# A change to a kernel

A Trainium2 kernel in raw Bass. Each change is traced through the code before it is run; then its result is given, and at the end why.

## The inputs

From the reference program:

~~~python
D_MODEL = 2048
BATCH = 1
SEQ = 1024
DEPTH = 1
DEC_BATCH = 8
DEC_SEQ = 8
PAST_LEN = 8192
PAGE_SIZE = 128
HEAD = 64
D_R = D_MODEL // 2
H_R = D_R // HEAD
R_W = 64
R_A = 64
D_SHIFT = 3 * D_R + R_W + R_A
CHUNK = 128
D_G = D_MODEL // 2
N_GROUPS = 8
GW = D_G // N_GROUPS
N_IN = D_SHIFT + D_R + 3 * D_G + 2 * D_MODEL
RMS_EPS = 1e-6
LN_EPS = 1e-5
GN_EPS = 64e-5
kernel_name = "rwkv7_chunk_sgu_gated_hybrid_step"
_drawn_inputs = setup_inputs
def setup_inputs(seed: int = 0) -> dict:
    key = jax.random.key(seed)
    ks = jax.random.split(key, 32)
    nrm = lambda k, shape, s: jax.random.normal(k, shape, jnp.float32) * s
    return {
        "x_prompt": nrm(ks[0], (BATCH, SEQ, D_MODEL), 1.0),
        "x_sample": nrm(ks[1], (DEC_BATCH, DEC_SEQ, D_MODEL), 1.0),
        "state_wkv": nrm(ks[2], (DEPTH, DEC_BATCH, H_R, HEAD, HEAD), 0.3),
        "state_shift": nrm(ks[3], (DEPTH, DEC_BATCH, 1, D_SHIFT), 1.0),
        "norm_g": 1.0 + nrm(ks[4], (DEPTH, D_MODEL), 0.05),
        "w_in": nrm(ks[5], (DEPTH, D_MODEL, N_IN), D_MODEL ** -0.5),
        "shift_mu": jax.random.uniform(ks[6], (DEPTH, D_SHIFT), jnp.float32, 0.1, 0.9),
        "w0": nrm(ks[7], (DEPTH, D_R), 0.5),
        "w2": nrm(ks[8], (DEPTH, R_W, D_R), 0.5 * R_W ** -0.5),
        "a0": nrm(ks[9], (DEPTH, D_R), 0.1),
        "a2": nrm(ks[10], (DEPTH, R_A, D_R), R_A ** -0.5),
        "k_k": 0.85 + nrm(ks[11], (DEPTH, D_R), 0.05),
        "k_a": 1.0 + nrm(ks[12], (DEPTH, D_R), 0.05),
        "r_k": nrm(ks[13], (DEPTH, H_R, HEAD), 0.1),
        "lnx_g": 1.0 + nrm(ks[14], (DEPTH, D_R), 0.05),
        "lnx_b": nrm(ks[15], (DEPTH, D_R), 0.02),
        "sgu_ln_g": 1.0 + nrm(ks[16], (DEPTH, D_G), 0.05),
        "sgu_ln_b": nrm(ks[17], (DEPTH, D_G), 0.02),
        "sgu_w": nrm(ks[18], (DEPTH, N_GROUPS, CHUNK, CHUNK), CHUNK ** -0.5),
        "sgu_b": 1.0 + nrm(ks[19], (DEPTH, N_GROUPS, CHUNK), 0.1),
        "w_proj_a": nrm(ks[20], (DEPTH, D_R, D_MODEL), D_R ** -0.5),
        "w_proj_b": nrm(ks[21], (DEPTH, D_G, D_MODEL), D_G ** -0.5),
        "w_out": nrm(ks[22], (DEPTH, D_MODEL, D_MODEL), D_MODEL ** -0.5),
        "final_norm_g": 1.0 + nrm(ks[23], (D_MODEL,), 0.05),
    }
def setup_inputs(seed=0):
    import zlib
    import numpy as np
    out = dict(_drawn_inputs(seed))
    spreads = {}
    factors = {'k_k': 4.522, 'lnx_g': 3.905, 'lnx_b': 8.0, 'sgu_ln_b': 2.882}
    for name, (base, spread) in spreads.items():
        noise = np.random.default_rng([zlib.crc32(name.encode()), seed]).standard_normal(out[name].shape)
        drawn = base * np.exp(spread * noise) if base else spread * noise
        out[name] = __import__('jax').numpy.asarray(drawn.astype(out[name].dtype))
    for name, factor in factors.items():
        out[name] = (out[name] * factor).astype(out[name].dtype)
    return out
~~~

## The kernel

This version passes the check below. Parts that the changes do not touch are left out, as marked.

~~~python
from contextlib import ExitStack
import concourse.bass as bass
from concourse import mybir
P = 128
D_MODEL, D_R, D_G = 2048, 1024, 1024
KT = D_MODEL // P
KH = D_R // P
HEAD = 64
PAIRS = D_R // P
PROMPT, BATCH, STEPS = 1024, 8, 8
SAMPLE = BATCH * STEPS
TOK = PROMPT + SAMPLE
# ... lines 13 to 17 left out
CH = 64
NCHUNK = PROMPT // CH
Q = 128
T_R, T_K, T_V, T_LR, T_GR = 0, 8, 16, 24, 25
T_U, T_VG, T_GG, T_GA, T_GB, NTILE = 33, 41, 49, 57, 73, 89
N_SHIFT = 25
BASE = 16
LEVELS = (16, 32)
# ... lines 26 to 31 stand in the diff
NHALF = 2
NSTEP = NHALF * (NCHUNK + 1)
NFRONT = T_U
# ... lines 35 to 41 stand in the diff
    row, col = np.arange(P)[:, None], np.arange(P)[None, :]
    tok, c = row % HEAD, np.arange(CH)[None, :]
    same_head = row // HEAD == col // HEAD
    same_seq = tok // STEPS == c // STEPS
# ... lines 46 to 52 stand in the diff
        "reset": np.broadcast_to(np.arange(HP * CH) % CH != 0, (P, HP * CH)),
        "sample_reset": np.broadcast_to(np.arange(HP * CH) % STEPS != 0, (P, HP * CH)),
        "rmask": tok // STEPS == np.arange(BATCH)[None, :],
    }
    for b in LEVELS:
        blk = np.arange(CH // 2)[None, :] // b
        t[f"lmask{b}"] = (tok >= 2 * b * blk + b) & (tok < 2 * b * (blk + 1))
    return np.concatenate([t[n].astype(np.float32).reshape(P, w) for n, w in TABLES.items()], 1)
def after(engine, sem, n):
    if not isinstance(n, int) or n > 0:
        engine.wait_ge(sem, n)
class Scope:
# ... lines 65 to 67 left out
    def sb(self, name, shape, dt=F32):
        return self.stack.enter_context(self.nc.sbuf_tensor(name, shape, dt))
    def ps(self, name, shape):
        return self.stack.enter_context(self.nc.psum_tensor(name, shape, F32))
    def sem(self, name):
        self.sems.append(self.nc.alloc_semaphore(name))
        return self.sems[-1]
# ... lines 75 to 77 left out
class Shared:
    def __init__(self, nc, sc, a, yT, sT):
        sem = sc.sem
        self.nc, self.w_in, self.w_proj, self.w_out = nc, a["w_in"], a["w_proj"], a["w_out"]
        self.xT, self.yT, self.sT = a["xT"], yT, sT
        two = lambda name, dt: [sc.sb(f"{name}{s}", [P, KT * P], dt) for s in range(2)]
        self.raw, self.wh, self.wl = two("w_raw", F32), two("w_hi", F32R), two("w_lo", F32R)
        self.xh, self.xl = sc.sb("x_hi", [P, KT, PW], F32R), sc.sb("x_lo", [P, KT, PW], F32R)
        self.ring_sb = sc.sb("x_ring", [P, 4 * PW])
        self.ring = [self.ring_sb[:, n * PW:(n + 1) * PW] for n in range(4)]
        self.rstd, self.g_sb = sc.sb("rstd", [P, TP]), sc.sb("norm_g_sb", [P, KT])
# ... lines 89 to 107 left out
    def high(self, act, n):
# ... lines 109 to 111 left out
        self.nc.scalar.activation(self.wh[s][:, :], self.raw[s][:, :], ACT.Copy).then_inc(self.hi_ready, 1)
    def low(self, dve, n):
        s = n % 2
        dve.wait_ge(self.hi_ready, n)
        dve.tensor_tensor(self.wl[s][:, :], self.raw[s][:, :], self.wh[s][:, :].bitcast(F32), SUB).then_inc(self.lo_ready, 1)
# ... lines 117 to 121 left out
    def x_high(self, act, q, k):
# ... lines 123 to 125 left out
        if q < NPIECE:
            self.nc.scalar.activation(self.xh[:, k, w], self.ring[k % 4][:, w], ACT.Copy,
                                      scale=self.g_sb[:, k:k + 1]).then_inc(self.xh_ready, 1)
# ... lines 129 to 141 left out
def phase_front(nc, sh, norm_g, mu, shiftT, z, shift_out):
    with ExitStack() as stack:
# ... lines 144 to 149 left out
        eps, ones = sc.sb("fr_eps", [P, 1]), sc.sb("fr_ones", [P, P])
# ... lines 151 to 174 left out
        quarter = lambda j: slice(j * KT * P // 4, (j + 1) * KT * P // 4)
        early = lambda ap: ap[:, 0:2 * PW].rearrange("p (c n) -> p c n", c=2)
        late = lambda ap: ap[:, 2 * PW:TP]
        with nc.Block() as block:
# ... lines 179 to 204 left out
            def _(act):
# ... lines 206 to 213 left out
                for n in range(KT):
                    act.wait_ge(x_loaded[n % R], 16 * (n // R + 1))
                    scale = g_sb[:, n:n + 1]
# ... lines 217 to 252 left out
            def _(dve):
# ... lines 254 to 267 left out
                for n in range(KT):
                    dve.wait_ge(xh_ready, n + 1)
                    scale = g_sb[:, n:n + 1]
# ... lines 271 to 319 left out
            def _(pe):
                pe.wait_ge(const_ready, 1)
                def products(s, k):
                    for w, x0, x12 in ((sh.wh, sh.xh, xh2), (sh.wh, sh.xl, xl2), (sh.wl, sh.xh, xh2)):
                        for c, (at, n) in enumerate(PIECES):
                            moving = x12[:, k, at - PW:at - PW + n] if c else x0[:, k, :]
                            mm = pe.matmul(acc[s][:, c, 0:n], w[s][:, k * P:(k + 1) * P], moving,
# ... lines 327 to 352 left out
class Stream:
# ... lines 354 to 358 left out
    TAIL = slice(2 * Q, 2 * Q + SAMPLE)
    def __init__(self, nc, sc, sh, a, z, sT, y_stored, slots):
        W, sem, G = self.W, sc.sem, self.G
        self.nc, self.sh, self.z, self.sT, self.y_stored = nc, sh, z, sT, y_stored
# ... lines 363 to 370 left out
        self.gate = sc.sb("st_gate", [P, W])
# ... lines 372 to 377 left out
        self.vsum, self.rs, self.mixed_sb = sc.sb("sgu_vsum", [P, W]), sc.sb("sgu_rs", [P, W]), sc.sb("sgu_mixed_sb", [P, W])
        self.sq = self.vt = two("sgu_vt", [P, W])
        self.lnp = sc.sb("sgu_ln", [P, 2, G])
        self.ones, self.ln_eps = sc.sb("sgu_ones", [P, P]), sc.sb("sgu_eps", [P, 1])
        self.sgu_loaded, self.w8_loaded, self.sgu_ready = sem("sgu_loaded"), sem("sgu_w8_loaded"), sem("sgu_ready")
        self.vsum_ready, self.mean_done, self.vc_ready = sem("vsum_ready"), sem("sgu_mean_done"), sem("vc_ready")
# ... lines 384 to 588 left out
    def apply_gate(self, dve, u):
        w, n = self.width(u), self.pairs(u)
        gate, out = self.gate[:, w], self.stage[u % 2][:, w]
# ... lines 592 to 610 left out
    def tensor_mixing(self, pe, u):
# ... lines 612 to 614 left out
        if at == self.MEAN:
            pe.wait_ge(self.evacuated, u)
            pe.wait_ge(self.vsum_ready, (q + 1) * (self.G - 1))
            pe.matmul(out[:, w], self.ones[:, :], self.vsum[:, w], start=True, stop=True).then_inc(self.mean_done, 1)
        if at == self.VAR:
            pe.wait_ge(self.evacuated, u)
            pe.wait_ge(self.vsq_added, (q + 1) * (self.G - 1))
            pe.matmul(out[:, w], self.ones[:, :], self.vsum[:, w], start=True, stop=True).then_inc(self.vsq_summed, 1)
        if n is not None and at % 2 == 0:
            pe.wait_ge(self.evacuated, u)
            pe.wait_ge(self.vn_ready, q * self.G + n + 1)
            for j in range(chunks):
                mm = pe.transpose(out[:, c(j)], self.vn[:, n, c(j)], self.ident)
            if q == self.LAST:
                mm = pe.transpose(out[0:SAMPLE, c(2)], self.vn[:, n, self.TAIL], self.ident)
            mm.then_inc(self.turn_done, 1)
        if n is not None and at % 2 == 1:
# ... lines 632 to 635 left out
            for j in range(chunks):
                mm = pe.matmul(out[:, c(j)], self.vt[n % 2][:, c(j)], self.wm[:, n, :], start=True, stop=True)
            if q == self.LAST:
                mm = pe.matmul(out[:, self.TAIL], self.vt[n % 2][0:SAMPLE, c(2)], self.w8[:, n, :], start=True, stop=True)
            mm.then_inc(self.mix_done, 1)
# ... lines 641 to 650 left out
    def tensor_slot(self, pe, j):
        sh = self.sh
        for t in self.steps(j):
# ... lines 654 to 665 left out
            for wt, x in ((sh.wh, sh.xh), (sh.wl, sh.xh), (sh.wh, sh.xl)):
                mm = pe.matmul(self.acc[s][:, w], wt[n][:, k * P:(k + 1) * P], x[:, k, w],
                               start=(k == 0 and wt is sh.wh and x is sh.xh), stop=(k == KT - 1 and x is sh.xl))
                if wt is sh.wl and self.renews(u) and k == KT - 1:
                    mm.then_inc(sh.x_used, 1)
            if k == KT - 1:
                mm.then_inc(sh.group_done, 1)
            elif self.renews(u):
                mm.then_inc(sh.x_used, 1)
def phase_mix(nc, sh, a, z, inv_a, inv_t, yT, sT):
    with ExitStack() as stack:
        sc = Scope(nc, stack)
        sb, sem = sc.sb, sc.sem
        K = 5
        J = CH // BASE
        LANES = 2 * HP * J
        FIRST, LAST = -1, NSTEP + 1
        y_stored = sem("y_stored")
        gm = Stream(nc, sc, sh, a, z, sT, y_stored, (LAST - FIRST + 1) * K)
        H2 = slice(0, HEAD), slice(HEAD, P)
        two = lambda name, shape: [sb(f"{name}{n}", shape) for n in range(2)]
        big = lambda name: sb(name, [P, HP, CH])
        zrk, zlr = two("zrk", [P, 2, HP, CH]), two("zlr", [P, CH])
        v_pad = two("v_pad", [P, HP, 2 * CH])
        lr = sb("lr", [HEAD, CH])
        swa, cum = sb("swa", [P, 2, HP, CH]), big("cum")
# ... lines 692 to 698 stand in the diff
        A_AT, R_AT = (1, 0), (0, 1)
        m = two("m", [P, HP, 2, 2, CH])
        at, t, tt = two("at", [P, HP, CH]), big("t"), two("tt", [P, HP, CH])
        pl = [big(f"p{b}") for b in LEVELS]
        blocks = sb("blocks", [LANES, 2, BASE, BASE])
        grown, upper = blocks[:, 0, :, :], blocks[:, 1, :, :]
        outer = sb("outer", [LANES, BASE, BASE])
        bkt, zz = two("bkt", [P, HP, P]), two("zz", [P, HP, P])
# ... lines 707 to 719 stand in the diff
        lrw, lrb, par_sb = sb("lrw", [P, D_R]), sb("lrb", [P, 2, PAIRS]), sb("par_sb", [P, 5, PAIRS])
        NST = BATCH * HP * HEAD
        sts = [ap.rearrange("p (b u c) -> p b u c", b=BATCH, u=HP) for ap in (gm.early[:, 0:NST], gm.constants[:, :])]
        xr = sb("xr", [P, HP, 2, CH])
        zmask = [gm.early[:, NST + n * HP * P:NST + (n + 1) * HP * P].rearrange("p (u c) -> p u c", u=HP) for n in range(2)]
        gm.ident = ident[:, :]
        bank = [sc.ps(f"bank{n}", [P, 512]) for n in range(6)]
        E0, E1, L0, L1, B0, B1 = range(6)
        EE, LL, BB = (E0, E1), (L0, L1), (B0, B1)
        LO, HI = slice(0, HP * CH), slice(HP * CH, 2 * HP * CH)
        by4 = lambda n: bank[n][:, :].rearrange("p (u c) -> p u c", u=HP)
        quarter = lambda n, side: bank[n][:, side].rearrange("p (u c) -> p u c", u=HP)
# ... lines 732 to 734 left out
        lr_ready, wa_done, wab_ready, sig_ready = sem("lr_ready"), sem("wa_done"), sem("wab_ready"), sem("sig_ready")
# ... lines 736 to 742 left out
        m_done, m_ready, at_ready = sem("m_done"), sem("m_ready"), sem("at_ready")
        bkw_ready, bkt_done, bkt_ready = sem("bkw_ready"), sem("bkt_done"), sem("bkt_ready")
        at_stored, at_taken, inv_stored = sem("at_stored"), sem("at_taken"), sem("inv_stored")
        inv_zeroed, t_loaded, outer_ready = sem("inv_zeroed"), sem("t_loaded"), sem("outer_ready")
        step_ready, upper_ready, lp_done, lp_ready = sem("step_ready"), sem("upper_ready"), sem("lp_done"), sem("lp_ready")
# ... lines 748 to 755 stand in the diff
        NL = len(LEVELS)
        S0 = 2 * NCHUNK
        flat = lambda ap: ap.rearrange("p u c -> p (u c)")
        chunk = lambda i: i // 2
        half = lambda i: i % 2
        pb = lambda buffers, i: buffers[i % 2]
        is_sample = lambda i: i >= S0
        pairs = lambda i: slice(HP * half(i), HP * half(i) + HP)
        par = lambda n, i: par_sb[:, n, pairs(i)].unsqueeze(2).broadcast_to([P, HP, CH])
        levels = lambda i: 0 if is_sample(i) else NL
        level_at = lambda i: min(i, S0) * NL
        grown_at = lambda i: min(i, S0) * (NL - 1)
        states_at = lambda i: min(i, S0) + max(i - S0, 0) * BATCH
        tokens = lambda i, at=0: slice(at + chunk(i) * CH, at + chunk(i) * CH + CH)
# ... lines 770 to 773 left out
        def low_half(n, part):
            return bank[n][:, part * HP * CH // 2:(part + 1) * HP * CH // 2].rearrange("p (u c) -> p u c", u=HP)
        def compact(n, part, b):
            return low_half(n, part).rearrange("p u (n b) -> p u n b", b=b)
        def s_load(sp, i):
# ... lines 779 to 785 left out
            sp.dma_start(v_pad[s][:, :, CH:2 * CH], z[T_V + f:T_V + f + HP, :, tokens(i, ZO)].rearrange("n p c -> p n c")
# ... lines 787 to 793 left out
        def s_store(sp, i):
            f = HP * half(i)
            sp.wait_ge(yo_ready, i + 1)
            sp.dma_start(yT[f:f + HP, :, tokens(i)].rearrange("n p c -> p n c"), yo[:, :, :]).then_inc(y_stored, 16)
# ... lines 798 to 806 left out
        def s_states(sp, i):
            f = half(i)
            sp.wait_ge(st_ready, states_at(i + 1))
# ... lines 810 to 815 left out
        def a_tanh(act, e):
            have_z(act, e)
            after(act, wa_done, 2 * e)
            nc.scalar.activation(lr[:, :], zlr[e % 2][0:HEAD, :], ACT.Tanh).then_inc(lr_ready, 1)
        def t_lowrank(pe, e):
# ... lines 821 to 824 left out
            for u in range(HP):
                w = slice((HP * half(e) + u) * P, (HP * half(e) + u + 1) * P)
                for j, moving in ((0, lr[:, :]), (1, zlr[e % 2][H2[1], :])):
                    mm = pe.matmul(quarter((E0, L0)[j], LO)[:, u, :], lrw[H2[j], w], moving, start=True, stop=True)
                    if u == HP - 1:
                        mm.then_inc(wa_done, 1)
        def v_bias(dve, e):
            for j in range(2):
                dve.wait_ge(wa_done, 2 * e + j + 1)
                dve.tensor_tensor(swa[:, j, :, :], quarter((E0, L0)[j], LO),
                                  lrb[:, j, pairs(e)].unsqueeze(2).broadcast_to([P, HP, CH]), ADD).then_inc(wab_ready, 1)
        def a_sigmoids(act, e):
            act.wait_ge(wab_ready, 2 * e + 2)
            nc.scalar.activation(swa[:, :, :, :], swa[:, :, :, :], ACT.Sigmoid).then_inc(sig_ready, 1)
        def v_scan(dve, e):
            dve.wait_ge(sig_ready, e + 1)
            dve.tensor_tensor_scan(flat(cum[:, :, :]), resets[is_sample(e)], flat(sw), 0.0, MUL, ADD).then_inc(cum_ready, 1)
        def v_k(dve, e):
            have_z(dve, e)
            after(dve, k_ready, e)
            dve.scalar_tensor_tensor(k2[:, :, :], sa, -1.0, par(1, e), ADD, MUL).then_inc(t1_ready, 1)
            dve.wait_ge(t1_ready, e + 1)
            dve.scalar_tensor_tensor(k2[:, :, :], k2[:, :, :], 1.0, k_of(e), ADD, MUL).then_inc(k2_ready, 1)
        def p_kk(pool, e):
# ... lines 849 to 851 left out
            pool.tensor_tensor(kk[:, :, :], k_of(e), par(0, e), MUL).then_inc(kkr_ready, 1)
        def p_cum1(pool, e):
            pool.wait_ge(cum_ready, e + 1)
            pool.tensor_tensor(sw, cum[:, :, :], sw, SUB).then_inc(cum1_ready, 1)
        def p_rk(pool, e):
            pool.wait_ge(k2_ready, e + 1)
            after(pool, bonus_done, e)
            pool.tensor_tensor(rk[:, :, :], r_of(e), k2[:, :, :], MUL).then_inc(rk_ready, 1)
            pool.wait_ge(rk_ready, e + 1)
            pool.tensor_tensor(rk[:, :, :], rk[:, :, :], par(2, e), MUL).then_inc(rkp_ready, 1)
        def p_k(pool, e):
            pool.wait_ge(exp_ready, 3 * e + 2)
            after(pool, m_done, 2 * e)
            pool.tensor_tensor(bk[:, :, 1, :], k2[:, :, :], en[:, :, :], MUL).then_inc(k_ready, 1)
        def a_exps(act, e):
# ... lines 867 to 869 left out
            nc.scalar.activation(ep[:, :, :], cum[:, :, :], ACT.Exp, scale=-DECAY).then_inc(exp_ready, 1)
            nc.scalar.activation(en[:, :, :], cum[:, :, :], ACT.Exp, scale=DECAY).then_inc(exp_ready, 1)
        def a_before(act, e):
            act.wait_ge(cum1_ready, e + 1)
            nc.scalar.activation(em[:, :, :], sw, ACT.Exp, scale=-DECAY).then_inc(exp_ready, 1)
# ... lines 875 to 877 left out
        def t_sumsq(pe, e):
            pe.wait_ge(sq_ready, e + 1)
            pe.wait_ge(wab_ready, 2 * e + 2)
            pe.matmul(bank[L0][:, LO], ones[:, :], flat(sq[:, :, :]), start=True, stop=True).then_inc(ss_done, 1)
        def a_norm(act, e):
            act.wait_ge(ss_done, e + 1)
            after(act, kk_ready, e)
            nc.scalar.activation(rn[:, :, :], quarter(L0, LO), ACT.Sqrt).then_inc(nrm_ready, 1)
        def p_clamp(pool, e):
            pool.wait_ge(nrm_ready, e + 1)
            pool.tensor_scalar(rn[:, :, :], rn[:, :, :], 1e-12, None, ALU.max).then_inc(clamp_ready, 1)
        def v_norm(dve, e):
            dve.wait_ge(clamp_ready, e + 1)
            dve.reciprocal(rn[:, :, :], rn[:, :, :]).then_inc(rn_ready, 1)
        def t_bonus(pe, e):
            pe.wait_ge(rkp_ready, e + 1)
            pe.wait_ge(wab_ready, 2 * e + 2)
            pe.matmul(bank[E0][:, LO], ones[:, :], flat(rk[:, :, :]), start=True, stop=True).then_inc(bonus_done, 1)
        def v_kk(dve, e):
            dve.wait_ge(rn_ready, e + 1)
            dve.tensor_tensor(kk[:, :, :], kk[:, :, :], rn[:, :, :], MUL).then_inc(kk_ready, 1)
            dve.wait_ge(kk_ready, e + 1)
            dve.tensor_tensor(bsa[:, :, :], kk[:, :, :], sa, MUL).then_inc(bsa_ready, 1)
        def v_a(dve, e):
            dve.wait_ge(exp_ready, 3 * e + 3)
            after(dve, y_done, e - 1)
            dve.scalar_tensor_tensor(pb(ar, e)[:, :, 1, :], kk[:, :, :], -1.0, em[:, :, :], MUL, MUL).then_inc(ar_ready, 1)
        def v_r(dve, e):
            for h in range(2):
                dve.tensor_tensor(pb(ar, e)[H2[h], :, 2 * h, :], r_of(e)[H2[h], :, :], ep[H2[h], :, :],
                                  MUL).then_inc(ar_ready, 1)
        def v_b(dve, e):
            dve.wait_ge(bonus_done, e + 1)
            after(dve, bonus_ready, e)
            dve.tensor_tensor(bv[:, :, :], quarter(E0, LO), v_of(e), MUL).then_inc(bv_ready, 1)
            dve.wait_ge(bsa_ready, e + 1)
            after(dve, bkw_ready, 2 * e)
            after(dve, m_done, 2 * e)
            dve.tensor_tensor(bk[:, :, 0, :], bsa[:, :, :], en[:, :, :], MUL).then_inc(b_ready, 1)
        def t_values(pe, c):
            have_z(pe, c)
            pe.wait_ge(bv_ready, c + 1)
            for u in range(HP):
                mm = pe.transpose(by4(E0)[:, u, :], pb(v_pad, c)[:, u, :], ident[:, :])
            mm.then_inc(vt_done, 1)
        def a_values(act, c):
            act.wait_ge(vt_done, c + 1)
            after(act, s_done, states_at(c - 1))
            nc.scalar.activation(pb(zz, c)[:, :, :], by4(E0), ACT.Copy).then_inc(zv_ready, 1)
        def t_m(pe, c):
# ... lines 928 to 932 left out
            for u in range(HP):
                for h in range(2):
                    mm = pe.matmul(by4(LL[h])[:, u, :], bk[H2[h], u, :, :].rearrange("p j c -> p (j c)"),
                                   pb(ar, c)[H2[h], u, h:h + 2, :].rearrange("p j c -> p (j c)"), start=True, stop=True)
                    if u == HP - 1:
                        mm.then_inc(m_done, 1)
        def v_mask(dve, c):
            after(dve, u_done, 2 * c - 2)
            after(dve, y_done, c - 1)
            for h in range(2):
                msk = masks[is_sample(c)][:, h * CH:h * CH + P].unsqueeze(1).broadcast_to([P, HP, P])
                dve.wait_ge(m_done, 2 * c + h + 1)
                dve.tensor_tensor(pb(m, c)[:, :, h, :, :].rearrange("p u j c -> p u (j c)"), by4(LL[h]), msk,
                                  MUL).then_inc(m_ready, 1)
        def v_at(dve, c):
            eye = ident[H2[0], H2[0]].unsqueeze(1).broadcast_to([HEAD, HP, HEAD])
            dve.wait_ge(m_ready, 2 * c + 2)
            after(dve, at_stored, 32 * c)
            for h in range(2):
                dve.tensor_tensor(pb(at, c)[H2[h], :, :], pb(m, c)[H2[0], :, h, A_AT[h], :], eye, ADD).then_inc(at_ready, 1)
        def v_wc(dve, c):
            src = ep[:, :, :].rearrange("p u (b t) -> p u b t", t=STEPS)[:, :, :, STEPS - 1]
            dve.tensor_copy(pb(wc, c)[:, :, :], src).then_inc(wc_ready, 1)
        def p_weigh(pool, c):
# ... lines 957 to 959 left out
            for j in range(2):
                if is_sample(c):
                    split = lambda ap: ap.rearrange("p u (b t) -> p u b t", t=STEPS)
                    pool.tensor_tensor(split(bkw[:, :, j, :]), split(bk[:, :, j, :]),
                                       split(ep[:, :, :])[:, :, :, STEPS - 1:STEPS].broadcast_to(
                                           [P, HP, BATCH, STEPS]), MUL).then_inc(bkw_ready, 1)
                else:
                    pool.tensor_tensor(bkw[:, :, j, :], bk[:, :, j, :], ep[:, :, CH - 1:CH].broadcast_to([P, HP, CH]),
                                       MUL).then_inc(bkw_ready, 1)
        def p_bonus(pool, c):
            pool.wait_ge(bv_ready, c + 1)
            after(pool, yv_ready, c - 1)
            pool.tensor_tensor(pb(bonus, c)[:, :, :], bv[:, :, :], par(4, c), ADD).then_inc(bonus_ready, 1)
        def t_bkt(pe, c):
# ... lines 974 to 977 left out
            for u in range(HP):
                mm = pe.transpose(by4(L1)[:, u, :], bkw[:, u, :, :].rearrange("p j c -> p (j c)"), ident[:, :])
            mm.then_inc(bkt_done, 1)
        def a_bkt(act, c):
            act.wait_ge(bkt_done, c + 1)
            nc.scalar.activation(pb(bkt, c)[:, :, :], by4(L1), ACT.Copy).then_inc(bkt_ready, 1)
# ... lines 984 to 1025 left out
        def t_level(pe, c, n):
# ... lines 1027 to 1035 left out
            for u in range(HP):
                for h in range(2):
                    mm = pe.matmul(low_half(E1, 0)[H2[h], u, :], pb(at, c)[H2[h], u, :], one_at(t[H2[h], u, :], b, 0),
                                   start=True, stop=True)
                    if u == HP - 1:
                        mm.then_inc(lp_done, 1)
        def t_grow(pe, c, n):
# ... lines 1043 to 1046 left out
            if n < levels(c) - 1:
                for u in range(HP):
                    for h in range(2):
                        mm = pe.matmul(low_half(E1, 1)[H2[h], u, :], pb(tt, c)[H2[h], u, :], one_at(pl[n][H2[h], u, :], b, 0),
                                       start=True, stop=True)
                        if u == HP - 1:
                            mm.then_inc(lt_done, 1)
            for u in range(HP):
                for h in range(2):
                    mm = pe.matmul(low_half(E1, 2)[H2[h], u, :], pl[n][H2[h], u, :], one_at(pb(tt, c)[H2[h], u, :], b, 1),
                                   start=True, stop=True)
                    if u == HP - 1:
                        mm.then_inc(ltt_done, 1)
        def v_level(dve, c, n):
# ... lines 1061 to 1063 left out
            msk = lmask[n][:, :].rearrange("p (n b) -> p n b", b=b).unsqueeze(1).broadcast_to([P, HP, CH // b // 2, b])
            dve.wait_ge(lp_done, 2 * (level_at(c) + n + 1))
            dve.tensor_tensor(split_at(pl[n][:, :, :], b, 0), compact(E1, 0, b), msk, MUL).then_inc(lp_ready, 1)
        def v_grow(dve, c, n):
# ... lines 1068 to 1071 left out
            if n < levels(c) - 1:
                dst = split_at(t[:, :, :], b, 0)
                dve.wait_ge(lt_done, 2 * (grown_at(c) + n + 1))
                dve.tensor_tensor(dst, dst, compact(E1, 1, b), ADD).then_inc(lt_ready, 1)
            dst = split_at(pb(tt, c)[:, :, :], b, 1)
            dve.tensor_tensor(dst, dst, compact(E1, 2, b), ADD).then_inc(ltt_ready, 1)
        def t_sample(pe, d):
            pe.wait_ge(sts_loaded[half(d)], 16)
            pe.wait_ge(m_ready, 2 * min(d + 2, NSTEP))
            if d == S0 + 1:
                pe.wait_ge(bkt_ready, NSTEP)
            pe.wait_ge(ar_ready, 3 * d + 3)
            pe.wait_ge(ltt_ready, level_at(d + 1))
            for u in range(HP):
                for h in range(2):
                    for b in range(BATCH):
                        e = slice(b * STEPS, (b + 1) * STEPS)
                        out = by4(LL[h])[H2[h], u, :].rearrange("p (j c) -> p j c", j=2)[:, :, e]
                        mm = pe.matmul(out, sts[half(d)][H2[h], b, u, :], pb(ar, d)[H2[h], u, h:h + 2, e], start=True, stop=True)
                    if u == HP - 1:
                        mm.then_inc(xr_done, 1)
        def a_sample(act, d):
            for h in range(2):
                act.wait_ge(xr_done, 2 * (d - S0) + h + 1)
                for j, at_j in ((0, A_AT[h]), (1, R_AT[h])):
                    nc.scalar.activation(xr[H2[h], :, j, :], by4(LL[h])[H2[h], :, at_j * CH:(at_j + 1) * CH],
                                         ACT.Copy).then_inc(xr_ready, 1)
# ... lines 1099 to 1105 stand in the diff
            else:
                after(pe, st_ready, d - 1)
            out = lambda u, h: quarter(BB[h], LO)[H2[h], u, :]
            for u in range(HP):
                for h in range(2):
                    if is_sample(d):
                        pe.matmul(out(u, h), xr[:, u, 0, :], ident[:, H2[h]], start=(u == 0), stop=False)
                    else:
                        pe.matmul(out(u, h), pb(ar, d)[H2[h], u, 1, :], pb(st, d)[H2[h], u, :], start=(u == 0), stop=False)
            for u in range(HP):
                for h in range(2):
                    mm = pe.matmul(out(u, h), pb(m, d)[:, u, h, A_AT[h], :], pb(zz, d)[:, u, H2[h]], start=False,
                                   stop=(u == HP - 1))
                    if u == HP - 1:
                        mm.then_inc(x_done, 1)
        def a_rhs(act, d):
            for h in range(2):
                act.wait_ge(x_done, 2 * d + h + 1)
                nc.scalar.activation(xst[H2[h], :, :], quarter(BB[h], LO)[H2[h], :, :], ACT.Copy).then_inc(x_ready, 1)
        def t_u(pe, d):
# ... lines 1126 to 1128 left out
            for u in range(HP):
                for h in range(2):
                    mm = pe.matmul(quarter(BB[h], LO)[H2[0], u, :], pb(tt, d)[H2[h], u, :], xst[H2[h], u, :],
                                   start=True, stop=True)
                    if u == HP - 1:
                        mm.then_inc(u_done, 1)
        def a_u(act, d):
            for h in range(2):
                act.wait_ge(u_done, 2 * d + h + 1)
                nc.scalar.activation(pb(zz, d)[H2[0], :, H2[h]], quarter(BB[h], LO)[H2[0], :, :], ACT.Copy).then_inc(u_ready, 1)
        def t_y(pe, d):
# ... lines 1140 to 1150 stand in the diff
            after(act, s_done, states_at(d) + b - 1)
            nc.scalar.activation(zmask[b % 2], pb(zz, d)[:, :, :], ACT.Copy,
                                 scale=rmask[:, b:b + 1]).then_inc(zmask_ready, 1)
        def t_state(pe, d, b):
            values = pb(zz, d)
            pe.wait_ge(bkt_ready, d + 1)
            if is_sample(d):
                values = zmask[b % 2]
                pe.wait_ge(zmask_ready, (d - S0) * BATCH + b + 1)
                after(pe, st_ready, states_at(d) + b)
            for u in range(HP):
                for h in range(2):
                    mm = pe.matmul(quarter(B0, LO)[H2[h], u, :], pb(bkt, d)[:, u, H2[h]], values[:, u, H2[h]],
                                   start=True, stop=True)
            mm.then_inc(s_done, 1)
        def state_of(d, b):
            return sts[half(d)][:, b, :, :] if is_sample(d) else pb(st, d)[:, :, :]
        def v_decay(dve, d, b):
            n = states_at(d) + b
            after(dve, st_ready, n)
            dve.wait_ge(wc_ready, d + 1)
            if is_sample(d):
                dve.wait_ge(sts_loaded[half(d)], 16)
            at_b = b if is_sample(d) else BATCH - 1
            dve.tensor_tensor(stw[:, :, :], state_of(d, b), pb(wc, d)[:, :, at_b:at_b + 1].broadcast_to([P, HP, HEAD]),
                              MUL).then_inc(stw_ready, 1)
        def v_state(dve, d, b):
            n = states_at(d) + b
            dve.wait_ge(stw_ready, n + 1)
# ... lines 1180 to 1226 stand in the diff
            return range(4 * o - 8, 4 * o - 4) if 2 <= o < 2 + BATCH // 4 else ()
        def masked_in(o):
            return {1: (0, 1), 2: (2, 3, 4, 5), 3: (6, 7)}.get(o, ())
        def tensor_slot(pe, o, c, e, d, f):
            if f is not None:
# ... lines 1232 to 1240 stand in the diff
                if o == 1:
                    t_level(pe, d, 1)
                    if is_sample(d):
                        t_sample(pe, d)
                if o == 2:
# ... lines 1246 to 1266 left out
                if o == 3:
                    t_bonus(pe, e)
        def vector_slot(dve, o, c, e, d, f):
            if f is not None:
                if o == 0:
# ... lines 1272 to 1282 stand in the diff
                if o == 1:
                    v_level(dve, d, 1)
                if o == 2:
                    v_grow(dve, d, 1)
# ... lines 1287 to 1294 stand in the diff
                        v_state(dve, d, b)
            if c is not None:
                if o == 0:
                    v_mask(dve, c)
                    v_at(dve, c)
# ... lines 1300 to 1314 left out
                    v_b(dve, e)
        def scalar_slot(act, o, c, e, d, f):
            if f is not None:
                if o == 0:
                    if is_sample(f):
# ... lines 1320 to 1326 stand in the diff
                    a_sample(act, d)
                if o == 2:
                    a_rhs(act, d)
                if o == 3:
                    a_u(act, d)
# ... lines 1332 to 1339 stand in the diff
                if o == 2:
                    a_bkt(act, c)
            if e is not None:
                if o == 0:
                    a_square(act, e)
# ... lines 1345 to 1397 left out
        with nc.Block() as block:
            @block.sync
            def _(sp):
# ... lines 1401 to 1406 left out
                sp.dma_start(zeros[0:P, :], flat(v_pad[1][:, :, :])).then_inc(inv_zeroed, 16)
                sp.dma_start(zeros[P:P + rest, :], flat(v_pad[1][0:rest, :, :])).then_inc(inv_zeroed, 16)
                sp.wait_ge(inv_zeroed, 32)
                all_slots(sp, sync_slot, gm.sync_slot)
                sp.wait_ge(st_ready, S0)
                for f in range(2):
                    sp.dma_start(a["pwkv_out"][:, HP * f:HP * f + HP, :], st[f][:, :, :]).then_inc(state_stored, 16)
# ... lines 1414 to 1454 left out
        W, sem = self.W, sc.sem
        self.mh, self.ml = sc.sb("tl_mh", [P, KT, W], F32R), sc.sb("tl_ml", [P, KT, W], F32R)
        two = lambda name, shape, dt=F32: [sc.sb(f"{name}{s}", shape, dt) for s in range(2)]
        self.gate, self.part, self.mo = two("tl_gate", [P, 2, W]), two("tl_part", [P, 2, W]), two("tl_mo", [P, W])
        self.xr, self.sq = two("tl_xr", [P, W]), two("tl_sq", [P, W])
        self.h = sc.sb("tl_h", [P, KT, W])
        self.ssq, self.rs = sc.sb("tl_ssq", [P, W]), sc.sb("tl_rs", [P, W])
        self.o = [sc.sb(f"tl_o{n}", [P, W]) for n in range(4)]
        self.g_sb, self.eps, self.ones = sc.sb("tl_g", [P, KT]), sc.sb("tl_eps", [P, 1]), sc.sb("tl_ones", [P, P])
# ... lines 1464 to 1473 left out
        self.rs_ready, self.o_ready = sem("tl_rs_ready"), sem("tl_o_ready")
def phase_tail(nc, sh, z, final_g, outT):
    with ExitStack() as stack:
# ... lines 1477 to 1485 left out
        with nc.Block() as block:
# ... lines 1487 to 1574 left out
            def _(dve):
# ... lines 1576 to 1603 left out
                def scale(q):
# ... lines 1605 to 1637 left out
            def _(pe):
                def products(u):
# ... lines 1640 to 1646 left out
                    for k in range(KT):
# ... lines 1648 to 1652 left out
                        for wt, x in ((sh.wh, xh), (sh.wh, xl), (sh.wl, xh)):
                            mm = pe.matmul(tl.acc[s][j][:, w], wt[n][:, k * P:(k + 1) * P], x[:, k, w],
# ... lines 1655 to 1731 left out
~~~

## The check

Each version is built for the chip and then run in the instruction-level simulator with its race detector on. The run must end, and the outputs must be finite and agree with the reference within bounds. A version can fail by a data race, a semaphore race, a deadlock, NaN or inf, wrong values, a read of memory that it has not written, or a refusal by the build. The simulator fills memory that was never written with NaN and refuses most reads of bytes that still belong to an earlier tile. The race detector takes semaphore waits and drains, with what follows from them, as order. Queue order serves between TensorE's matmuls and transposes, except in the row-tile case below; on another engine it does not order a compute instruction's write after an earlier compute instruction's read, whatever the distance. It also counts as data races, when nothing orders them, two engines on one PSUM bank and 32-partition quadrant, reads included; two matmuls from different row tiles of one tiling mode into one bank and quadrant; and two Pool instructions in which different Q7 cores both read or both write the same 16 partitions, the cores being counted from each operand's start partition. A wait on an engine's compute instruction covers its earlier compute instructions. Most reads of SBUF or PSUM bytes last written under another tensor's name are refused, padding included.

## Change 1, to the kernel above

~~~diff
--- before.py
+++ after.py
@@ -26,6 +26,7 @@
 RMS_EPS, LN_EPS, GN_EPS = 1e-6, 1e-5, 64e-5
 DECAY = 0.6065306597126334
 F32, F32R = mybir.dt.float32, mybir.dt.float32r
+AXIS_X = mybir.AxisListType.X
 ALU, ACT = mybir.AluOpType, mybir.ActivationFunctionType
 MUL, ADD, SUB = ALU.mult, ALU.add, ALU.subtract
 HP = PAIRS // 2
@@ -35,7 +36,7 @@
 GATED = [T_GG + n // 2 if n % 2 == 0 else T_U + n // 2 for n in range(2 * KH)]
 STREAM = [*range(T_VG, T_VG + KH), *range(T_GA, T_GA + KH), *GATED, *range(T_GA + KH, NTILE)]
 N_MIX = NFRONT + NPIECE * len(STREAM)
-TABLES = {"ident": P, "avg": P, "ones": P, "mask": 3 * CH, "sample_mask": 3 * CH, "reset": HP * CH, "sample_reset": HP * CH,
+TABLES = {"ident": P, "ones": P, "mask": 3 * CH, "sample_mask": 3 * CH, "reset": HP * CH, "sample_reset": HP * CH,
           "rmask": BATCH, **{f"lmask{b}": CH // 2 for b in LEVELS}}
 def tables():
     import numpy as np
@@ -46,7 +47,6 @@
     causal = np.stack([tok <= c, tok < c, tok <= c], 1)
     t = {
         "ident": row == col,
-        "avg": same_head / HEAD,
         "ones": same_head,
         "mask": causal,
         "sample_mask": causal & same_seq[:, None, :],
@@ -692,7 +692,7 @@
         sw, sa = swa[:, 0, :, :], swa[:, 1, :, :]
         ep, en, em = big("ep"), big("en"), big("em")
         kk, sq = big("kk"), big("sq")
-        rn, rs = big("rn"), big("rs")
+        rn = big("rn")
         k2, rk, bsa, bv = big("k2"), big("rk"), big("bsa"), big("bv")
         bk, bkw = sb("bk", [P, HP, 2, CH]), sb("bkw", [P, HP, 2, CH])
         ar = two("ar", [P, HP, 3, CH])
@@ -707,13 +707,15 @@
         xst = sb("xst", [P, HP, HEAD])
         st, stw = two("st", [P, HP, HEAD]), sb("stw", [P, HP, HEAD])
         bonus, gate, wc = two("bonus", [P, HP, CH]), two("gate", [P, HP, CH]), two("wc", [P, HP, BATCH])
-        y, ysq, yo = big("y"), big("ysq"), big("yo")
+        y, yg, yo = big("y"), big("yg"), big("yo")
+        ysq = yg
+        ysum, sd = sb("ysum", [P, HP, 1]), sb("sd", [P, HP, 1])
         tab = sb("tab", [P, sum(TABLES.values())])
         col, at_col = {}, 0
         for name, width in TABLES.items():
             col[name] = tab[:, at_col:at_col + width]
             at_col += width
-        ident, avg, rmask, ones = col["ident"], col["avg"], col["rmask"], col["ones"]
+        ident, rmask, ones = col["ident"], col["rmask"], col["ones"]
         masks, resets = (col["mask"], col["sample_mask"]), (col["reset"], col["sample_reset"])
         lmask = [col[f"lmask{b}"] for b in LEVELS]
         eps = sb("gn_eps", [P, 1])
@@ -748,8 +750,8 @@
         lt_done, lt_ready, ltt_done, ltt_ready = sem("lt_done"), sem("lt_ready"), sem("ltt_done"), sem("ltt_ready")
         x_done, x_ready, u_done, u_ready = sem("x_done"), sem("x_ready"), sem("u_done"), sem("u_ready")
         s_done, stw_ready, st_ready, y_done = sem("s_done"), sem("stw_ready"), sem("st_ready"), sem("y_done")
-        y_ready, mean_done, yc_ready, ysq_ready = sem("y_ready"), sem("mean_done"), sem("yc_ready"), sem("ysq_ready")
-        var_done, sd_ready, rs_ready = sem("var_done"), sem("sd_ready"), sem("rs_ready")
+        ysum_ready, yc_ready, ysq_ready = sem("ysum_ready"), sem("yc_ready"), sem("ysq_ready")
+        var_ready, sd_ready, rs_ready, turn_y_done = sem("var_ready"), sem("sd_ready"), sem("rs_ready"), sem("turn_y_done")
         yn_ready, yg_ready, yv_ready = sem("yn_ready"), sem("yg_ready"), sem("yv_ready")
         yo_ready = sem("yo_ready")
         xr_done, xr_ready, zmask_ready, state_stored = sem("xr_done"), sem("xr_ready"), sem("zmask_ready"), sem("state_stored")
@@ -1099,7 +1101,6 @@
         def t_rhs(pe, d):
             pe.wait_ge(zv_ready, d + 1)
             pe.wait_ge(m_ready, 2 * d + 2)
-            after(pe, sd_ready, d)
             after(pe, yc_ready, d)
             if is_sample(d):
                 pe.wait_ge(xr_ready, 4 * (d - S0 + 1))
@@ -1140,11 +1141,13 @@
             pe.wait_ge(u_ready, 2 * d + 2)
             for u in range(HP):
                 out = lambda h: quarter(B1, LO)[H2[h], u, :]
-                if not is_sample(d):
-                    for h in range(2):
-                        pe.matmul(out(h), pb(st, d)[:, u, :], pb(ar, d)[:, u, 2 * h, :], start=True, stop=False)
                 for h in range(2):
-                    mm = pe.matmul(out(h), pb(zz, d)[:, u, H2[h]], pb(m, d)[:, u, h, R_AT[h], :], start=is_sample(d), stop=True)
+                    if is_sample(d):
+                        pe.matmul(out(h), xr[:, u, 1, :], ident[:, H2[h]], start=True, stop=False)
+                    else:
+                        pe.matmul(out(h), pb(ar, d)[:, u, 2 * h, :], pb(st, d)[:, u, :], start=True, stop=False)
+                for h in range(2):
+                    mm = pe.matmul(out(h), pb(m, d)[:, u, h, R_AT[h], :], pb(zz, d)[:, u, H2[h]], start=False, stop=True)
             mm.then_inc(y_done, 1)
         def a_zmask(act, d, b):
             act.wait_ge(u_ready, 2 * d + 2)
@@ -1180,47 +1183,48 @@
             dve.wait_ge(y_done, d + 1)
             dve.wait_ge(s_done, n + 1)
             dve.tensor_tensor(state_of(d, b), stw[:, :, :], quarter(B0, LO), ADD).then_inc(st_ready, 1)
-        def a_y(act, d):
-            act.wait_ge(y_done, d + 1)
-            after(act, yo_ready, d)
-            nc.scalar.activation(y[:, :, :], quarter(B1, LO), ACT.Copy).then_inc(y_ready, 1)
-        def v_sample_y(dve, d):
+        def v_center(dve, d):
             dve.wait_ge(y_done, d + 1)
-            dve.wait_ge(yo_ready, d)
-            dve.tensor_tensor(y[:, :, :], quarter(B1, LO), xr[:, :, 1, :], ADD).then_inc(y_ready, 1)
-        def t_mean(pe, d):
-            pe.wait_ge(y_ready, d + 1)
-            pe.wait_ge(st_ready, states_at(d + 1))
-            pe.matmul(bank[B0][:, HI], avg[:, :], flat(y[:, :, :]), start=True, stop=True).then_inc(mean_done, 1)
-        def v_center(dve, d):
-            dve.wait_ge(mean_done, d + 1)
-            dve.tensor_tensor(y[:, :, :], y[:, :, :], quarter(B0, HI), SUB).then_inc(yc_ready, 1)
+            dve.tensor_reduce(ysum[:, :, :], quarter(B1, LO), axis=AXIS_X, op=ADD).then_inc(ysum_ready, 1)
+            dve.wait_ge(ysum_ready, d + 1)
+            after(dve, turn_y_done, d)
+            dve.scalar_tensor_tensor(y[:, :, :], ysum[:, :, :].broadcast_to([P, HP, HEAD]), -1.0 / HEAD, quarter(B1, LO),
+                                     MUL, ADD).then_inc(yc_ready, 1)
         def a_ysq(act, d):
             act.wait_ge(yc_ready, d + 1)
+            after(act, yv_ready, d)
             nc.scalar.activation(ysq[:, :, :], y[:, :, :], ACT.Square).then_inc(ysq_ready, 1)
-        def t_var(pe, d):
-            pe.wait_ge(ysq_ready, d + 1)
-            pe.matmul(bank[B1][:, HI], avg[:, :], flat(ysq[:, :, :]), start=True, stop=True).then_inc(var_done, 1)
+        def v_var(dve, d):
+            dve.wait_ge(ysq_ready, d + 1)
+            after(dve, yn_ready, d)
+            dve.tensor_reduce(sd[:, :, :], ysq[:, :, :], axis=AXIS_X, op=ADD).then_inc(var_ready, 1)
         def a_sd(act, d):
-            act.wait_ge(var_done, d + 1)
-            after(act, yn_ready, d)
-            nc.scalar.activation(rs[:, :, :], quarter(B1, HI), ACT.Sqrt, bias=eps[:, 0:1]).then_inc(sd_ready, 1)
-        def v_rs(dve, d):
+            act.wait_ge(var_ready, d + 1)
+            nc.scalar.activation(sd[:, :, :], sd[:, :, :], ACT.Sqrt, bias=eps[:, 0:1], scale=1.0 / HEAD).then_inc(sd_ready, 1)
+        def v_scale(dve, d):
             dve.wait_ge(sd_ready, d + 1)
-            dve.reciprocal(rs[:, :, :], rs[:, :, :]).then_inc(rs_ready, 1)
-        def v_scale(dve, d):
+            dve.reciprocal(sd[:, :, :], sd[:, :, :]).then_inc(rs_ready, 1)
             dve.wait_ge(rs_ready, d + 1)
-            dve.tensor_tensor(y[:, :, :], y[:, :, :], rs[:, :, :], MUL).then_inc(yn_ready, 1)
+            dve.tensor_tensor(y[:, :, :], y[:, :, :], sd[:, :, :].broadcast_to([P, HP, HEAD]), MUL).then_inc(yn_ready, 1)
+        def t_turn_y(pe, d):
+            pe.wait_ge(yn_ready, d + 1)
+            after(pe, yg_ready, d)
+            for u in range(HP):
+                for h in range(2):
+                    mm = pe.matmul(quarter(B0, HI)[H2[h], u, :], y[H2[h], u, :], ident[H2[h], H2[h]], start=True, stop=True)
+            mm.then_inc(turn_y_done, 1)
+        def v_gain(dve, d):
+            dve.wait_ge(turn_y_done, d + 1)
+            dve.wait_ge(var_ready, d + 1)
+            dve.tensor_tensor(yg[:, :, :], quarter(B0, HI), par(3, d), MUL).then_inc(yg_ready, 1)
         def p_out(pool, d):
-            pool.wait_ge(yn_ready, d + 1)
-            pool.tensor_tensor(y[:, :, :], y[:, :, :], par(3, d), MUL).then_inc(yg_ready, 1)
             pool.wait_ge(yg_ready, d + 1)
             pool.wait_ge(bonus_ready, d + 1)
-            pool.tensor_tensor(y[:, :, :], y[:, :, :], pb(bonus, d)[:, :, :], ADD).then_inc(yv_ready, 1)
+            after(pool, y_stored, 16 * d)
+            pool.tensor_tensor(yo[:, :, :], yg[:, :, :], pb(bonus, d)[:, :, :], ADD).then_inc(yv_ready, 1)
             pool.wait_ge(yv_ready, d + 1)
             pool.wait_ge(gate_loaded[d % 2], 16 * (d // 2 + 1))
-            after(pool, y_stored, 16 * d)
-            pool.tensor_tensor(yo[:, :, :], y[:, :, :], pb(gate, d)[:, :, :], MUL).then_inc(yo_ready, 1)
+            pool.tensor_tensor(yo[:, :, :], yo[:, :, :], pb(gate, d)[:, :, :], MUL).then_inc(yo_ready, 1)
         def states_in(d, o):
             if not is_sample(d):
                 return (0,) if o == 2 else ()
@@ -1232,9 +1236,8 @@
                 if o == 0:
                     for b in states_in(f, 3):
                         t_state(pe, f, b)
-                    t_mean(pe, f)
-                if o == 1:
-                    t_var(pe, f)
+                if o == 2:
+                    t_turn_y(pe, f)
             if d is not None:
                 if o == 0:
                     t_grow(pe, d, 0)
@@ -1272,11 +1275,11 @@
                     for b in states_in(f, 3):
                         v_decay(dve, f, b)
                         v_state(dve, f, b)
-                    v_center(dve, f)
+                    v_var(dve, f)
                 if o == 1:
-                    v_rs(dve, f)
+                    v_scale(dve, f)
                 if o == 2:
-                    v_scale(dve, f)
+                    v_gain(dve, f)
             if d is not None:
                 if o == 0:
                     v_grow(dve, d, 0)
@@ -1287,8 +1290,7 @@
                     if not is_sample(d):
                         v_decay(dve, d, 0)
                 if o == 4:
-                    if is_sample(d):
-                        v_sample_y(dve, d)
+                    v_center(dve, d)
                     for b in states_in(d, 2):
                         if is_sample(d):
                             v_decay(dve, d, b)
@@ -1320,7 +1322,6 @@
                         for b in masked_in(3):
                             a_zmask(act, f, b)
                     a_ysq(act, f)
-                if o == 1:
                     a_sd(act, f)
             if d is not None:
                 if o == 1 and is_sample(d):
@@ -1332,8 +1333,6 @@
                 if is_sample(d):
                     for b in masked_in(o - 2):
                         a_zmask(act, d, b)
-                elif o == 4:
-                    a_y(act, d)
             if c is not None:
                 if o == 0:
                     a_values(act, c)
~~~

### Trace

1. Hunks in order.
- `AXIS_X` is added. `"avg"` leaves `TABLES` and `tables()`, so `tab` shrinks by 128 columns.
- `rs` goes. `ysq` becomes an alias of the new `yg`. `ysum` and `sd`, both [128,4,1], appear.
- Semaphores `y_ready`, `mean_done`, `var_done` go; `ysum_ready`, `var_ready`, `turn_y_done` come.
- `t_rhs` loses `after(pe, sd_ready, d)`.
- `t_y` swaps stationary and moving operands, bank B1 LO; the sample part takes `xr` through `ident`.
- `a_y`, `v_sample_y`, `t_mean`, `t_var`, `v_rs` go. `v_center`, `v_var`, `v_scale`, `t_turn_y` (B0 HI), `v_gain` (B0 HI), `p_out` are new or rewritten.
- Slots: `t_turn_y(f)` and `v_gain(f)` at o=2, `v_scale(f)` at o=1, `v_var(f)` and `a_sd(f)` at o=0, `v_center(d)` at o=4.

2. Algebra of `t_y`. For a prompt step, `pe.matmul(out(h), pb(ar, d)[:, u, 2 * h, :], pb(st, d)[:, u, :], ...)` gives 64 tokens by 64 values on partitions `H2[h]`. The contraction runs over 128 partitions, so the unused half of `ar[..., 2h, :]` must be zero. The removed line contracted the same two operands over the same 128 partitions, only with the roles exchanged, so the sum has the same terms. The masked part `m^T zz` is also tokens by values. For a sample step, `xr[:, u, 1, :]` against `ident[:, H2[h]]` picks `xr[64h+v, u, 1, token]`, which is the term that the vector add supplied before.

3. Do the flags of `t_y` lose a partial sum? For u=0, h=0 starts on quadrants 0-1 and h=1 on quadrants 2-3 of B1; both second matmuls then accumulate. For u=1 a new start clears only bits, and the u=0 data is complete. The Trainium skill's PSUM page says that `first_mm` clears bits, not data. At u=3 the same holds, and `y_done` rises on the last matmul.

4. Statistics. The reduce sums 64 values along the free axis for each token and pair. Then `y = -ysum/64 + B1`, with one PSUM tensor input, which is legal for VectorE. `v_var` sums the squares; `a_sd` gives `sqrt(sum/64 + eps)`; the reciprocal follows behind `sd_ready` and the product behind `rs_ready`. Each partition half is one head of one token, so the group is right. `t_turn_y` multiplies `y[H2[h], u, :]` by the identity and restores features by tokens on `H2[h]`, which fits `par(3, d)` and `bonus`.

5. SBUF reuse.
- `ysum`: the reduce of d writes over what step d-1 read. It waits `y_done` d+1, and the PE passed `after(pe, yc_ready, d)` before that. Closed.
- `y`: `v_center(d)` waits `turn_y_done` d, so the transpose of d-1 has read it. `a_ysq` of d-1 lies earlier in that chain.
- `sd`: `after(dve, yn_ready, d)` precedes the reduce of d.
- `yg`/`ysq`: `a_ysq(d)` waits `yv_ready` d, after the Pool read of d-1. `v_gain(d)` waits `var_ready` d+1, after the read by `v_var(d)`.
- `yo`: `p_out` waits `y_stored` 16d before its first write, and `yv_ready` before the in-place product.
- `xr`: `a_sample(d+1)` waits `xr_done`, which a PE instruction behind `t_y(d)` raises.

6. B1 across steps. `v_center(d)` is the only reader of the finished y. The next B1 writer is `t_rhs(d+1)`, which waits `yc_ready` >= d+1. The dropped `sd_ready` wait guarded B1 HI, which nothing uses now. Closed.

7. B0 before the transpose. `v_state(f)` reads B0 LO; does `t_turn_y(f)` write B0 too soon? It waits `yn_ready` f+1, raised by `v_scale(f)`, which stands behind `v_state(f)` on VectorE in both prompt (o=4 of the step before) and sample (o=0) cases. That wait covers it. The removed `t_mean` wait on `st_ready` is thus replaced.

8. Row tiles. `t_turn_y` h=0 uses rows 0-63 into B0 quadrants 0-1; h=1 uses rows 64-127 into quadrants 2-3. `t_rhs` and `t_u` write B0 with h=0 from rows 0-63 into quadrants 0-1. No quadrant of B0 meets two row tiles of one tiling mode.

9. B0 after the transpose. Which wait holds the next B0 writer behind `v_gain(f)`, which reads `quarter(B0, HI)` on all four quadrants? Take f=0, d=1.
- PE at o=2: the f block runs first, so `t_turn_y(0)` waits `yn_ready` 1, writes B0 HI, and raises `turn_y_done` to 1.
- VectorE at o=2: `v_gain(0)` waits `turn_y_done` 1, then reads B0 HI and raises `yg_ready` to 1.
- PE later: `t_rhs(1)` writes `quarter(BB[0], LO)`, which is B0, quadrants 0-1.

The waits of `t_rhs(1)` are `zv_ready` 2, `m_ready` 4, `yc_ready` 1, and `after(pe, st_ready, 0)`, which is no wait. The first belongs to `a_values(1)` and the second to `v_mask(1)`, both issued a step earlier. `yc_ready` 1 is `v_center(0)`, ahead of `v_gain(0)` on VectorE. None implies `yg_ready` 1. The only PE wait on `yg_ready` is in `t_turn_y(1)`, a step later.

10. Can the order come from elsewhere? The call of `t_rhs` is in left-out lines, but the o=0 and o=1 blocks of `d` are printed and lack it, so it comes at o=2 or later, behind `t_turn_y(f)`. `a_rhs(d)` sits at o=2 and `a_u(d)` at o=3, which points to o=2. The second `t_grow` depends on `v_level(d, 1)`, issued at o=1 before `v_gain`. The VectorE instruction behind `v_gain` is `v_grow(d, 1)`, whose result `tt` serves `t_u`, not `t_rhs`. The removed code read B0 HI in `v_center` and guarded it with `after(pe, yc_ready, d)`; that name now marks only the B1 read.

11. Do disjoint columns excuse it? HI is columns 256-511 and LO is 0-255, but both lie in one 2 KiB bank. The Trainium skill's PSUM page says that two engines on one bank and quadrant collide even at different addresses, so quadrants 0-1 of B0 are exposed. A middle step, d=17, f=16, has `yc_ready` 17 against a needed `yg_ready` 17. At sample d=33, `xr_ready` 8 comes from ScalarE copies of o=1 and does not help either.

12. Weighing. Algebra, flags, SBUF hand-overs and B1 close; no circular wait appears, since `t_turn_y(f)` needs only `v_scale(f)` and `v_gain(f-1)`. What remains is `v_gain(f)` reading B0 while `t_rhs(f+1)` may write it, first at f=0. The residual doubt is an ordering wait in the left-out part between them. The forecast is a data race in the form of a PSUM bank conflict.

Verdict before the run: it fails with a data race (chance of passing: 12 in 100).

### Result

The version failed with a data race.

~~~text
PsumBankConflict: PSUM bank conflict (core 0): DVE READ(bank4) and the earlier PE WRITE(bank4) both use PSUM bank 6, partitions 0-31, and nothing orders them: the earlier instruction is PE instruction #5723 and engine DVE is only synchronized with PE instructions through #5708.
Prior Instruction I-17838 :  PE Matmult out=[dt.float32@bank4_set+192:[[512, 64], [1, 64]]] in=[dt.float32@st1_set+192:[[256, 64], [1, 64]], dt.float32@ar1_set+640:[[768, 64], [1, 64]]] start_tensor_calc=False stop_tensor_calc=False tile_size=(64, 64) tile_position=(0, 0) 
Current Instruction I-13116 : DVE TensorTensor wait:S[var_ready]>=1 out=[dt.float32@yg_set:[[256, 128], [1, 256]]] in=[dt.float32@bank4_set+256:[[512, 128], [1, 256]], dt.float32@par_sb_set+24:[[40, 128], [1, 4], [0, 64]]] op=AluOpType.mult  update:S[yg_ready]++1
~~~

## Trying a fix

Step 9 found it. `bank4` is B0: `v_gain(0)`, the DVE read with `var_ready` >= 1 at offset 256, meets PE #5723, the `t_rhs(1)` write at +192 from `st1` and `ar1`. A repair can hold `t_rhs(d)` until `yg_ready` is d; its other waits end too early.

~~~diff
--- before.py
+++ after.py
@@ -1103,4 +1103,5 @@
             pe.wait_ge(m_ready, 2 * d + 2)
             after(pe, yc_ready, d)
+            after(pe, yg_ready, d)
             if is_sample(d):
                 pe.wait_ge(xr_ready, 4 * (d - S0 + 1))
~~~

`yg_ready` reaches d when `v_gain(d - 1)` has read B0, so `t_rhs(d)` and the later B0 writers of that step follow the read. No cycle appears: `v_gain(d - 1)` needs `t_turn_y(d - 1)`, which likely precedes `t_rhs(d)` on the PE, and `var_ready`. At d = 0 the wait vanishes. The risk is a second race hidden by this one, where a left-out part leaned on the removed `y_ready` or `sd_ready` waits; that seems small. Chance of passing: 81 in 100.

The patched version passed the check.

The run confirms that holding `t_rhs(d)` for `yg_ready` d removes the conflict and that no second fault shows; the patched version was not run on a chip. The patch cures the fault. It gives up the overlap of `v_gain(d - 1)` with all of `t_rhs(d)`, its B1 half included. The same wait with d + 1 at the end of `t_turn_y` would also order the pair, but hold PE sooner. The place of `t_rhs` behind `t_turn_y` was likely, not printed.

## Why change 1 failed

Two engines on one bank and quadrant conflict even in disjoint columns. The check states it for a bank and quadrant without naming columns; the Trainium skill's PSUM page states that disjoint columns collide too.

Before the change `v_center` read B0 HI, and `after(pe, yc_ready, d)` in `t_rhs` held the next writer behind it.

On a chip, that page reports error 1004 and wrong read data when such accesses overlap. Whether they overlap in this kernel was not run.

The trace in hindsight. The forecast was right, and by the real cause. Step 9 decided it; step 11 closed the excuse of disjoint columns.

Step 8 is false in "`t_rhs` and `t_u` write B0 with h=0 from rows 0-63": the second matmul of `t_rhs` contracts `pb(m, d)[:, u, h, A_AT[h], :]` over all 128 rows, as does the sample `xr[:, u, 0, :]`. The step also omits `t_state`, which writes B0 from 128 rows. This does not touch the finding.

Step 4 is false in "Each partition half is one head of one token": for each pair, a half holds one head for 64 tokens, one token to a partition. The sums along the free axis are right all the same.

Step 10 inferred the place of `t_rhs` at o=2 or later, since its call is left out. The message settles that no unseen wait orders this pair, and the patched version passes once `t_rhs` itself has the wait.

To carry over. When a new result is put in the free half of a PSUM bank, list every access of another engine to the whole bank in the same quadrants, reads included, and check that waits, those of the later of the two accesses or ones ahead of it in its queue, order it against the new accesses; a wait kept from an older reader may now mark a different read.
